# Transformer block with gated linear attention, top-k sparse attention and two feed-forwards

A Trainium2 kernel in Tile, and a series of changes to it. Each change is traced through the code, then its result is given.

The kernel runs a feed-forward, a mixer and a second feed-forward over 1024 tokens, splitting many operands into a high and a low part so that three matmuls stand for one precise product. Weights pass through `Weights`, which keeps `RING = 6` pairs of `whi` and `wlo` tiles and makes them on calls of `need`. In the mixer, Python generators interleave the steps of `gla_pair` (`side`) with projections (`fill`), and `in_order` chains the TensorEngine instructions written inside it. Projections accumulate in the two `pj` slots of `ps_pj`; `stage_split` reads each projection of `dk_items` and `dq_steps` into `og0` and `og1` tiles and stores them to DRAM for `attend`. `gla_pair` takes its output tiles `og` from the same two tags, and for `p == 1 and i == 1` its two `po` tiles come from `pj` as well.

## The inputs

The reference program's inputs, by name, type and shape:

~~~text
x: float32 [1, 1024, 1024]
w_in: float32 [1, 1024, 3672]
w_gla_a2: float32 [1, 16, 256]
b_gla_a: float32 [1, 256]
gla_norm_g: float32 [1, 128]
w_out: float32 [1, 1024, 1024]
ffn1_w_gu: float32 [1, 1024, 5632]
ffn1_w_down: float32 [1, 2816, 1024]
ffn2_w_gu: float32 [1, 1024, 5632]
ffn2_w_down: float32 [1, 2816, 1024]
ln1_g: float32 [1, 1024]
ln1_b: float32 [1, 1024]
ln2_g: float32 [1, 1024]
ln2_b: float32 [1, 1024]
ln3_g: float32 [1, 1024]
ln3_b: float32 [1, 1024]
~~~

## The kernel

This version passes the check below. Parts that the changes do not touch are left out, as marked.

~~~python
from contextlib import ExitStack, contextmanager
import concourse.bass as bass
import concourse.tile as tile
from concourse import mybir
from concourse.masks import make_identity
F32 = mybir.dt.float32
F32R = mybir.dt.float32r
BF16 = mybir.dt.bfloat16
F16 = mybir.dt.float16
I32 = mybir.dt.int32
U8 = mybir.dt.uint8
AF = mybir.ActivationFunctionType
ALU = mybir.AluOpType
PSUM = bass.MemoryType.PSUM
DRAM = bass.MemoryType.DRAM
P = 128
T = 1024
D = 1024
KD = D // P
FF = 2816
NF = FF // P
NB = T // P
HT = T // 2
HP = P // 2
TOPK = 256
ALPHA = 2.0**0.25
LN_EPS = 1e-5
RMS_EPS = 1e-6
NEG = -3.0e38
DROP = -1.0e30
RING = 6
C_GQ, C_GK, C_GV, C_GG, C_GA = 0, 256, 512, 1024, 1536
C_DQ, C_DK, C_DV, C_IQ, C_IK, C_END = 1552, 2064, 2576, 3088, 3600, 3672
R_IW, R_GA = 64, 96
class Weights:
# ... lines 36 to 43 left out
    def add(self, view, loads, clear=False):
        self.descs.append((view, loads, clear))
        return len(self.descs) - 1
    def need(self, first, last, ring=RING):
        top = min(first + ring - 1, len(self.descs) - 1)
        assert last <= top
        while len(self.made) <= top:
            self._make(len(self.made))
# ... lines 52 to 67 left out
    def get(self, i):
        return self.made[i]
    def raw(self, name):
        self.turn += 1
        pool = self.more if self.more and self.turn % 2 else self.pool
        return pool.tile([P, 1024], F32, tag="raw", name=name, bufs=2)
    def pair(self, name):
        return [
            self.pool.tile([P, 1024], F32R, tag=t, name=f"{t}{name}", bufs=RING) for t in ("whi", "wlo")
        ]
    def split(self, dst, src):
        hi, lo = dst
        self.nc.scalar.activation(hi, src, AF.Copy)
        self.nc.vector.tensor_sub(lo, src, hi)
def v_cols(t):
    return t.rearrange("p (k f) -> p k f", k=KD)
def v_rows(t):
    return t.rearrange("p (k f) -> p k f", k=2)
def v_flat(t):
    return t
def whole(v):
    return v
class Block:
    def __init__(self, ctx, tc, aps):
# ... lines 92 to 96 left out
        E = ctx.enter_context
        self.const = E(tc.tile_pool(name="const", bufs=1))
        self.small = E(tc.tile_pool(name="small", bufs=3))
        self.dram = E(tc.tile_pool(name="dram", bufs=1, space=DRAM))
        self.wpool = E(tc.tile_pool(name="wpool", bufs=1))
        self.ps_pj = E(tc.tile_pool(name="ps_pj", bufs=2, space=PSUM))
        self.ps_tp = E(tc.tile_pool(name="ps_tp", bufs=2, space=PSUM))
        self.ident = self.const.tile([P, P], F32, name="ident")
        make_identity(nc, self.ident)
        self.neghalf = self.const.tile([P, 4], F32, name="neghalf")
# ... lines 107 to 114 left out
    def in_order(self, *engines):
        body = self.nc.cur_bb.bb.instructions
        last = body[-1]
        yield
        body = self.nc.cur_bb.bb.instructions
        start = next(k for k in reversed(range(len(body))) if body[k] is last) + 1
        prev = {}
        for i in body[start:]:
            if i.engine in (engines or (mybir.EngineType.PE,)) and i.name not in self.loose:
                if i.engine in prev:
                    self.tc.add_manual_dep(
                        i,
                        prev[i.engine].name,
                        mybir.DependencyInfo(mybir.DependencyClass.NoSync, mybir.DependencyReason.DATA),
                        reason="in_order",
                    )
                prev[i.engine] = i
    @contextmanager
    def any_order(self):
        last = self.nc.cur_bb.bb.instructions[-1]
        yield
        body = self.nc.cur_bb.bb.instructions
        start = next(k for k in reversed(range(len(body))) if body[k] is last) + 1
        self.loose.update(i.name for i in body[start:])
    def uid(self, s):
        self._ntile += 1
        return f"{s}_{self._ntile}"
    def new_half(self, slot, names=("xh", "xl"), shape=(P, KD, HT), dt=F32R):
        return [
            self.xpool.tile(list(shape), dt, tag=f"{s}{slot}", name=self.uid(s), bufs=1) for s in names
        ]
    def new_xT(self, slots=(0, 1)):
        halves = [self.new_half(i) for i in slots]
        return [[h[j] for h in halves] for j in range(2)]
    def split_T(self, src, b, xT, k0=0, k1=KD):
# ... lines 150 to 152 left out
        for g in range(k0, k1, 4):
            pt = self.ps_tp.tile([P, 4, P], F32, tag="tp", name=self.uid("tp"))
# ... lines 155 to 158 left out
    def split_cat(self, c, b, xT):
        self.split_T(c, b, xT, k1=4)
        xh, xl = [x[b // 4][:, 4:8, (b % 4) * P : (b % 4) * P + P] for x in xT]
        dsa = c[:, 512:].rearrange("p (k t) -> p k t", k=4)
        self.nc.scalar.activation(xh, dsa, AF.Copy)
        self.nc.vector.tensor_sub(xl, dsa, xh)
    def rsqrt(self, dst, src, n):
        self.nc.gpsimd.tensor_tensor(dst, src, self.neghalf[:, :n], ALU.pow)
    def bcast_row(self, pool, src, name):
        t = pool.tile([P, D], F32, tag=name, name=self.uid(name), bufs=1)
        self.tc.keep_in_program_order(self.nc.sync.dma_start(t, src.to_broadcast([P, D])))
        return t
    def layer_norm(self, t, g_bc, b_bc, scale=1.0, st=None):
        nc = self.nc
        made = st is not None
        if not made:
            st = self.small.tile([P, 2, 6], F32, tag="st", name=self.uid("st"))
            for c in range(2):
                nc.vector.bn_stats(st[:, c, :], t[:, c * 512 : (c + 1) * 512])
        mv = self.small.tile([P, 2], F32, tag="mv", name=self.uid("mv"))
        nc.vector.bn_aggr(mv, st)
        ve = self.small.tile([P, 1], F32, tag="ve", name=self.uid("ve"))
        nc.vector.tensor_scalar(ve, mv[:, 1:2], LN_EPS / scale**2, None, ALU.add)
        rs = self.small.tile([P, 1], F32, tag="rs", name=self.uid("rs"))
# ... lines 183 to 188 left out
        else:
            nb = self.small.tile([P, 1], F32, tag="nb", name=self.uid("nb"))
# ... lines 191 to 194 left out
    DOWN = (("A11", "11"), ("S2", "T2"), ("A12", "21"), ("S4", "22"), ("S1", "T1"), ("S3", "T3"), ("A22", "T4"))
    def two_sums(self, hl, first, second):
        for i, name in enumerate((first, second)):
            self.sums[name] = [t[:, 4 * i : 4 * i + 4, :] for t in hl]
    def turn_in(self, src, j, name):
        pt = self.ps_tp.tile([P, 4, P], F32, tag="tp", name=self.uid("tp"))
        for k in range(4):
            self.nc.tensor.transpose(pt[:, k, :], src[:, k * P : (k + 1) * P], self.ident)
        self.w.split([t[:, :, j * P : (j + 1) * P] for t in self.sums[name]], pt)
    def feed(self, b, t):
        names = ("12", "22") if b >= NB // 2 else ("11", "21")
        for i, name in enumerate(names):
            self.turn_in(t[:, i * 512 : i * 512 + 512], b % 4, name)
    def quad_raw(self, w_gu, c0, halves=(0, 1)):
        r = []
        for k in halves:
            t = self.w.raw(self.uid("rw")).rearrange("p (k f) -> p k f", k=4)
            self.nc.sync.dma_start(t, w_gu[k * 512 : (k + 1) * 512, c0 : c0 + 256].rearrange("(k p) f -> p k f", p=P))
            r.append(t)
        return r
# ... lines 215 to 222 left out
    def quad_weights(self, r, out):
        G = self.nc.gpsimd
# ... lines 225 to 251 left out
    def bank(self, ps):
        pool, tag, n = ((ps, "y", 2), (ps, "z", 2), (self.ps_pj, "pj", 2))[self.turn % 3]
        self.turn += 1
        return pool.tile([P, HT], F32, tag=tag, name=self.uid("pq"), bufs=n)
    def c_tile(self, cp, name):
        i = self.made_c % sum(n for _, n in cp)
        self.made_c += 1
        pool, n = cp[0] if i < cp[0][1] else cp[1]
        return pool.tile([P, HT], F32, tag="c", name=self.uid(name), bufs=n)
    def quad(self, a, weights, ps, cp):
        nc = self.nc
        V = nc.vector
        def product(left, right):
            bank = self.bank(ps)
            self.product(bank, a[left], right)
            return bank
        def tile(name):
            return self.c_tile(cp, name)
# ... lines 270 to 288 left out
    def gate_up(self, w_gu, first, fills, ps, cp, h_dram, w_down, t_dram):
        nc = self.nc
        V = nc.vector
        def fill(items):
            assert not self.fill
            self.step = 0
            self.fill = list(items)
        def quad(g, i):
            a = {}
            w = self.quad_weights(self.quad_raw(w_gu, i * FF + 2 * g * P), a)
            next(w)
            return self.quad(a, w, ps, cp)
# ... lines 301 to 329 left out
        assert not self.fill
        yield
        store(0, [h[f, c] for f in range(2) for c in "12"], [self.c_tile(cp, "s") for _ in range(3)])
        for g in range(1, NF // 2):
# ... lines 334 to 344 left out
    def down_sums(self, w_down, t_dram, i):
        nc = self.nc
        G = nc.gpsimd
# ... lines 348 to 360 left out
    def down(self, w_down, h_dram, t_dram, ps, load, after_block, after_all=None, ordered=None):
        nc = self.nc
        V = nc.vector
# ... lines 364 to 381 left out
        def upto(n):
            while len(made) < min(n, len(self.DOWN) * ng):
                made.append(prepare(*divmod(len(made), ng)))
        def add(bank, r, m, i):
            hl = made[m * ng + i]
            lh, ll = [x[:, r * P : (r + 1) * P] for x in hl]
            wh, wl = [x[:, HT:] for x in hl]
            for n, (left, right) in enumerate(((lh, wh), (lh, wl), (ll, wh))):
                nc.tensor.matmul(bank, left, right, start=(i == 0 and n == 0), stop=(i == ng - 1 and n == 2))
        def res(c, y):
            V.scalar_tensor_tensor(c, c, 2.0 * ALPHA, y, ALU.mult, ALU.add)
        def inc(c, y):
            V.tensor_add(c, c, y)
        def stat(b, c):
            if b not in stats:
                stats[b] = self.small.tile([P, 2, 6], F32, tag="stats", name=self.uid("st"), bufs=NB)
            V.bn_stats(stats[b][:, c, :], acc[b][:, c * 512 : (c + 1) * 512])
# ... lines 399 to 441 left out
        for m, (name, _) in enumerate(self.DOWN):
            pools = ((self.ps_tp, "tp"), (self.ps_pj, "pj")) if m % 2 else ((ps, "z"), (ps, "y"))
            out = [pool.tile([P, 512], F32, tag=t, name=self.uid("pd"), bufs=2) for pool, t in pools for _ in range(2)]
            ends = range(ng - (tail if m == last else 2), ng)
            pinned = ExitStack()
            if m == last and ordered:
                ordered.enter_context(self.in_order())
                pinned.enter_context(self.in_order(mybir.EngineType.Activation, mybir.EngineType.DVE))
            for grp in (range(0, 2), *([i] for i in range(2, ends[0])), ends):
                upto(m * ng + grp[-1] + 3)
                if grp is ends:
                    while turns and m == last:
                        after_all(*turns.pop(0), acc)
                    pinned.close()
                for r in range(4):
                    for i in grp:
                        add(out[r], r, m, i)
                    if grp is ends:
                        finish(name, r, out[r])
                if m == last and turns:
                    after_all(*turns.pop(0), acc)
                if acc is None:
# ... lines 464 to 467 left out
    def mixer_units(self, w_in, w_out):
        add = self.w.add
        def cols(c0):
            return w_in[:, c0 : c0 + P].rearrange("(k p) f -> p k f", p=P)
# ... lines 472 to 507 left out
        gla_units(1)
        u["dq"] = [add(v_cols, [(whole, cols(C_DQ + t * P))]) for t in range(4)]
        u["out"] = []
        for c in range(2):
# ... lines 512 to 527 left out
    def proj_feat(self, u, i, xT, m=P):
        return list(self.proj_steps(u, i, xT, m))[-1]
    def proj_steps(self, u, i, xT, m=P):
        nc = self.nc
        xh, xl = xT[0][i], xT[1][i]
        wh, wl = self.w.get(u)
        pt = self.ps_pj.tile([P, 512], F32, tag="pj", name=self.uid("pf"))
        for k in range(KD):
            nc.tensor.matmul(pt[:m], wh[:, k, :m], xh[:, k, :], start=(k == 0), stop=False)
            nc.tensor.matmul(pt[:m], wh[:, k, :m], xl[:, k, :], start=False, stop=False)
            nc.tensor.matmul(pt[:m], wl[:, k, :m], xh[:, k, :], start=False, stop=(k == KD - 1))
            yield pt
    def proj_tok(self, u, b, xT):
        return list(self.tok_steps(u, b, xT))[-1]
    def tok_steps(self, u, b, xT):
# ... lines 543 to 545 left out
        pt = self.ps_pj.tile([P, 512], F32, tag="pj", name=self.uid("pt"))
        for k in range(KD):
            wh, wl = self.w.get(u + k // 2)
            nc.tensor.matmul(pt, xh[:, k, cols], wh[:, k % 2, :], start=(k == 0), stop=False)
            nc.tensor.matmul(pt, xh[:, k, cols], wl[:, k % 2, :], start=False, stop=False)
            nc.tensor.matmul(pt, xl[:, k, cols], wh[:, k % 2, :], start=False, stop=(k == KD - 1))
            yield pt
    def index_parts(self, u, xT, ip, mT, between, later):
        nc = self.nc
        ik_hi = ip[0].tile([P, T], F32R, name="ik_hi")
        ik_lo = ip[0].tile([P, T], F32R, name="ik_lo")
        iq = []
        self.w.need(u["m"], u["iq"][3])
        for i in range(2):
            ts = slice(i * HT, (i + 1) * HT)
            iq.append([ip[i].tile([P, HT], F32R, name=f"iq{i}{h}") for h in range(8)])
# ... lines 562 to 579 left out
            for _ in between:
                pass
            if i == 0:
                yield
                between = later.pop()((ik_hi, ik_lo, iq))
        yield ik_hi, ik_lo, iq
    def index_weights(self, mT, wI, half):
        nc = self.nc
        pw = self.ps_tp.tile([P, 4, 32], F32, tag="tp", name=self.uid("pw"))
# ... lines 589 to 594 left out
    def index_scores(self, b, parts, wI, ip, sp, ps, scores):
# ... lines 596 to 598 left out
        sc = scores[b] = sp.tile([P, n], F32, name=f"score{b}")
        w = n if n <= 512 else n // 2
        for c0 in range(0, n, w):
            for h in range(8):
                pt = ps[h % 2].tile([P, 512], F32, tag="ps", name=self.uid("ps"))
# ... lines 604 to 606 left out
                r = ip.tile([P, 512], F32, tag="relu", name=self.uid("relu"), bufs=2)
# ... lines 608 to 614 left out
                if h == 3:
                    yield
            yield
        nc.gpsimd.memset(sc[0:64, n - 64 : n], NEG)
    def search_keys(self, scores, keep, sp, tp):
        nc = self.nc
        V = nc.vector
        turn = sp.tile([P, 32], I32, name="turn")
        for i in range(31):
            nc.gpsimd.memset(turn[:, i : i + 1], (1 << i) | (1 << i >> 1))
        nc.gpsimd.memset(turn[:, 31:32], 1 << 30)
        V.tensor_scalar(turn[:, 31:32], turn[:, 31:32], -1, None, ALU.bitwise_xor)
        state = []
        for gi, grp in enumerate(((2, 3, 4, 5), (6,), (7,))):
            s = {"blocks": grp, "act": gi >= 1, "id": gi, "n": (grp[-1] + 1) * P}
            t = keep.tile([P, 3, len(grp)], I32, name=f"search{gi}")
            s.update((k, t[:, j, :]) for j, k in enumerate(("ge", "thr", "cnt")))
            state.append(s)
        def count(s, value):
            count = s["cnt"].bitcast(F32)
            for j, b in enumerate(s["blocks"]):
                n = (b + 1) * P
                thr = s["thr"].bitcast(F32)[:, j : j + 1]
                cnt = count[:, j : j + 1]
                if s["act"]:
                    junk = tp.tile([P, 2 * T], BF16, tag="work", name=self.uid("junk"), bufs=1)
                    nc.scalar.activation(junk[:, :n], scores[b], AF.Sign, bias=thr, scale=-1.0, accum_out=cnt)
                else:
                    junk = sp.tile([P, s["n"]], U8, tag=f"junk{s['id']}", name=self.uid("junk"), bufs=1)
                    V.tensor_scalar(junk[:, :n], scores[b], thr, None, ALU.is_ge, ALU.add, accum_out=cnt)
            if s["act"]:
                V.tensor_scalar(s["ge"], count, float(s["n"] - 2 * TOPK + 1), value, ALU.is_le, ALU.mult)
            else:
                V.tensor_scalar(s["ge"], count, TOPK - 0.5, value, ALU.is_ge, ALU.mult)
        for s in state:
            V.memset(s["thr"], 0)
        for s in state:
            count(s, -1.0)
            V.tensor_scalar(s["thr"], s["ge"], turn[:, 31:32], None, ALU.bitwise_xor)
        for p in range(30, -1, -1):
            for s in state:
                count(s, float(1 << p))
                xor = (ALU.bitwise_xor, ALU.bitwise_xor)
                if len(s["blocks"]) == 1:
                    V.tensor_scalar(s["thr"], s["thr"], turn[:, p : p + 1], s["ge"], *xor)
                else:
                    V.scalar_tensor_tensor(s["thr"], s["thr"], turn[:, p : p + 1], s["ge"], *xor)
        found = {}
        for s in state:
            for j, b in enumerate(s["blocks"]):
                found[b] = (s["thr"].bitcast(F32)[:, j : j + 1], s["act"])
        return found
    def keep_keys(self, b, score, found, one, big):
        V = self.nc.vector
        n = (b + 1) * P
        tau, act = found
        if act:
            self.next_above(tau, score, n, big)
        work = big().bitcast(F16).rearrange("p (c w) -> p c w", c=2)
        eq, cum = work[:, 0, :n], work[:, 1, :n]
        above = self.small.tile([P, 1], F32, tag="mx", name=self.uid("above"))
        V.tensor_scalar(cum, score, tau, None, ALU.is_gt, ALU.add, accum_out=above)
        V.tensor_scalar(eq, score, tau, None, ALU.is_equal)
        left = self.small.tile([P, 1], F32, tag="nm", name=self.uid("left"))
        V.tensor_scalar(left, above, -1.0, float(TOPK), ALU.mult, ALU.add)
        V.tensor_tensor_scan(cum, one.to_broadcast([P, n]), eq, 0.0, ALU.mult, ALU.add)
        V.scalar_tensor_tensor(eq, cum, left, eq, ALU.is_le, ALU.mult)
        V.tensor_scalar(cum, score, tau, None, ALU.is_gt)
        V.tensor_add(eq, eq, cum)
        bias = score.bitcast(BF16)[:, :n]
        V.tensor_scalar(bias, eq, -1.0, -DROP, ALU.add, ALU.mult)
        return bias
    def next_above(self, tau, score, n, big):
        V = self.nc.vector
        drop = big()
        cnt = self.small.tile([P, 1], F32, tag="mx", name=self.uid("na_cnt"))
        V.tensor_scalar(drop[:, :n], score, tau, None, ALU.is_gt, ALU.add, accum_out=cnt)
        V.tensor_scalar(drop[:, :n], score, tau, -NEG, ALU.is_le, ALU.mult)
        low = self.small.tile([P, 1], F32, tag="nm", name=self.uid("na_low"))
# ... lines 694 to 703 left out
        more = self.small.tile([P, 1], I32, tag="more", name=self.uid("na_more"), bufs=1)
        V.tensor_scalar(more, cnt, TOPK - 0.5, None, ALU.is_ge)
        V.copy_predicated(tau, more, low)
    def gla_masks(self, pool):
        nc = self.nc
        V = nc.vector
        col = pool.tile([P, P], I32, name="mcol")
        row = pool.tile([P, P], I32, name="mrow")
# ... lines 712 to 715 left out
        for s in range(6):
            L = 1 << s
            a = pool.tile([P, HP // L, L], I32, tag=f"ma{s % 2}", name=self.uid("ma"), bufs=1)
# ... lines 719 to 721 left out
            masks[L] = self.const.tile([P, HP // L, L], U8, name=f"mask{L}")
            V.tensor_scalar(masks[L], a, 1, None, ALU.is_equal)
        return masks
    def gla_pair(self, p, g, gp, go, sgp, ps, masks, consts, o_dram):
        nc = self.nc
        V = nc.vector
        mT, wa2, ba, ones, heads, kz, qz, qe = consts
        bT = gp.tile([P, T], F32, tag="bT", name=self.uid("bT"), bufs=1)
        az = [gp.tile([P, HT], F32, tag="ee", name=self.uid("az"), bufs=2) for _ in range(2)]
        mz = kz
        for i in range(2):
            pz = ps[0].tile([P, 512], F32, tag="ps", name=self.uid("pz"))
# ... lines 734 to 745 left out
        for i in range(2):
            nc.scalar.activation(az[i], az[i], AF.Ln, bias=1.0)
            V.tensor_sub(mz[i], mz[i], az[i])
            for b in range(4):
# ... lines 750 to 756 left out
                )
        yield
        gq, gk, gv, gg = g[p]
        states = [None]
        ebl = gp.tile([P, NB], F32, tag="ebl", name=self.uid("ebl"), bufs=2)
        nc.scalar.activation(ebl, bT.rearrange("p (b t) -> p b t", t=P)[:, :, P - 1], AF.Exp, scale=1.0 / 16)
        def turned_keys(i):
# ... lines 764 to 767 left out
            else:
                el = gp.tile([P, HT], F32, tag="ee", name=self.uid("el"), bufs=2)
# ... lines 770 to 773 left out
            pk = self.ps_tp.tile([P, 4, P], F32, tag="tp", name=self.uid("pk"))
            for j in range(4):
                nc.tensor.transpose(pk[:, j, :], ke[:, j * P : (j + 1) * P], self.ident)
            if not p:
                kt = gp.tile([P, 4, P], F32, tag="ee", name=self.uid("kt"), bufs=2)
            nc.scalar.activation(kt, pk, AF.Copy)
            return kt
        def states_of(i, kt):
            last = NB - 1 - 4 * i
            pkv = self.ps_tp.tile([P, 4, P], F32, tag="tp", name=self.uid("pkv"))
# ... lines 784 to 790 left out
            for j in range(min(4, last)):
                b = 4 * i + j
                new = gp.tile([P, P], F32, tag="state", name=self.uid("state"), bufs=5)
# ... lines 794 to 798 left out
        for i in range(2):
            ts = slice(i * HT, (i + 1) * HT)
            if not p:
                kt = turned_keys(i)
                yield
                states_of(i, kt)
                yield
            at = go.tile([P, 4, 2, P], F32, tag="at", name=self.uid("at"), bufs=1)
            for step, L in enumerate((0, 64, 32, 16, 8, 4, 2, 1)):
                if p and L == 4:
                    kt = turned_keys(i)
                if L == 8:
                    eb = gp.tile([P, HT], F32, tag="ee", name=self.uid("eb"), bufs=2)
# ... lines 812 to 814 left out
                if L == 0:
                    qk = kz[1]
                    nc.gpsimd.tensor_mul(qk, gk[:, ts], gq[:, ts])
                    pd = ps[0].tile([P, 8], F32, tag="ps", name=self.uid("pd"))
# ... lines 819 to 826 left out
                    )
                    yield
                    continue
                n = HT // (2 * L)
                ee = gp.tile([P, HT], F32, tag="ee", name=self.uid("ee"), bufs=2)
# ... lines 832 to 842 left out
                pa = [t.tile([P, 4, HP], F32, tag="ps", name=self.uid("pa")) for t in ps]
# ... lines 844 to 854 left out
                for h in range(2):
                    if L == HP:
                        nc.scalar.activation(at[:HP, :, h, HP:], pa[h][:HP], AF.Copy)
                    else:
# ... lines 859 to 862 left out
                        )
                if p and L == 2:
                    states_of(i, kt)
                yield
            if p == 1 and i == 1:
                po = [self.ps_pj.tile([P, 4, P], F32, tag="pj", name=self.uid("po")) for _ in range(2)]
            else:
                po = [t.tile([P, 4, P], F32, tag="ps", name=self.uid("po")) for t in ps]
            for j in range(4):
# ... lines 872 to 879 left out
                if j % 2:
                    yield
            for h in range(2):
                ss = go.tile([P, 4], F32, tag="ss", name=self.uid("ss"), bufs=2)
                og = sgp.tile([P, 4, P], F32, tag=f"og{h}", name=self.uid("og"))
                sq = go.tile([P, P], BF16, tag="sq", name=self.uid("sq"), bufs=1)
# ... lines 886 to 888 left out
                rs = go.tile([P, 4], F32, tag="grs", name=self.uid("grs"), bufs=2)
# ... lines 890 to 902 left out
                )
                yield
    def load_q(self, b, q_dram, tiles):
        nc = self.nc
# ... lines 907 to 916 left out
    def attend(self, kst, vt, bias, q_dram, qp, ep, tp, rp, ps, begin, end):
        nc = self.nc
        V = nc.vector
        sums, es, ets, out = {}, {}, {}, {}
        def logits(x):
# ... lines 922 to 927 left out
            if h == 0:
                sums[b] = tp.tile([P, 8], F32, tag="sm", name=self.uid("sm"), bufs=2)
# ... lines 930 to 932 left out
            pl = ps.tile([P, 2, 512], F32, tag="lg", name=self.uid("lg"), bufs=2)
# ... lines 934 to 938 left out
            e = ep[x % 3].tile([P, T], F32, tag="e", name=self.uid("e"), bufs=1)
            mx = self.small.tile([P, 1], F32, tag="mx", name=self.uid("mx"))
# ... lines 941 to 950 left out
            nm = self.small.tile([P, 1], F32, tag="nm", name=self.uid("nm"))
# ... lines 952 to 954 left out
        def turned(x):
# ... lines 956 to 958 left out
            for g in range(0, b + 1, 4):
                m = min(4, b + 1 - g)
                pt = self.ps_tp.tile([P, 4, P], F32, tag="tp", name=self.uid("tpe"))
                for i in range(m):
                    nc.tensor.transpose(pt[:, i, :], e[:, (g + i) * P : (g + i + 1) * P], self.ident)
                et = tp.tile([P, 4, P], F32, tag="et", name=self.uid("et"), bufs=4)
# ... lines 965 to 969 left out
        def values(p):
            b, q = divmod(p, 4)
            if q == 0:
                out[b] = self.ps_pj.tile([P, 4, P], F32, tag="pj", name=self.uid("pv"))
# ... lines 974 to 984 left out
        def divided(b, cat):
            dsa = cat[:, 512:].rearrange("p (k t) -> p k t", k=4)
            V.tensor_copy(dsa, out.pop(b))
            rc = rp.tile([P, 8], F32, tag="rc", name=self.uid("rc"), bufs=2)
            V.reciprocal(rc, sums.pop(b))
            rb = self.ps_tp.tile([P, 4, P], F32, tag="tp", name=self.uid("rb"))
# ... lines 991 to 996 left out
        with self.in_order():
            for x in range(3):
                logits(x)
            for p in range(4 * NB):
                b, q = divmod(p, 4)
                if q == 0:
                    cat = begin(b)
                    if b + 1 < NB and b + 1 not in self.q_tiles:
                        self.load_q(b + 1, q_dram, qp[(b + 1) % 2])
                turned(2 * p)
# ... lines 1007 to 1014 left out
    def run(self):
        nc, tc, a = self.nc, self.tc, self.a
        x, out = a["x"], a["out"]
        w_in, w_out = a["w_in"][0], a["w_out"][0]
        um = self.mixer_units(w_in, w_out)
        self.w.spare = range(um["gvg", 0], um["out"][0] + 4)
        x1_dram = self.dram.tile([T, D], F32, name="x1_dram")
        og_dram = self.dram.tile([T, 512], F32, name="og_dram")
        q_dram, k_dram = [
            [[self.dram.tile([512, HT], F32, name=f"{t}_{s}{i}") for s in ("hi", "lo")] for i in range(2)]
            for t in ("q", "k")
        ]
        dv_dram = [self.dram.tile([HT, 512], F32, name=f"dv_dram{i}") for i in range(2)]
        with tc.tile_pool(name="masks", bufs=1, reuse_waits="tile") as mkp:
            masks = self.gla_masks(mkp)
        h_dram = [
            [self.dram.tile([7, P, HT], F32, name=f"h{n}_dram{g}") for g in range(NF // 2)] for n in range(2)
        ]
        t_dram = [
            [self.dram.tile([2, P, D], F32, name=f"t{n}_dram{g}") for g in range(NF // 2)] for n in range(2)
        ]
        x2_dram = self.dram.tile([T, D], F32, name="x2_dram")
        firsts, seconds = range(NB // 2), range(NB // 2, NB)
        def front(n, first, blocks, held, left, ps, early, fed):
            V, G = nc.vector, nc.gpsimd
            def t(b, half):
                return blocks[b][:, half * 512 : half * 512 + 512]
            def turned(j, name):
                src = {"T1": (j, 0), "T3": (j + 4, 0), "T2": (j + 4, 1), "T4": (j, 1)}
                src.update({"21": (j, 1), "12": (j + 4, 0), "22": (j + 4, 1)})
                def item():
# ... lines 1046 to 1050 left out
                    if (j, name) == (0, "T1"):
                        held.pop().close()
                        pool = left.enter_context(tc.tile_pool(name=f"t1_{n}", bufs=1, reuse_waits="tile"))
                        self.sums["T1"] = [pool.tile([P, 4, HT], F32R, name=f"t1{p}_{n}") for p in ("h", "l")]
                    self.turn_in(t(*src[name]), j, name)
                    if (j, name) == (3, "T4"):
                        held.pop().close()
                        cp.append((left.enter_context(tc.tile_pool(name=f"prod{n}", bufs=1, reuse_waits="tile")), 8))
                return item
            def spread(at, gap, items):
                return [(at + int(gap * i), turned(*item)) for i, item in enumerate(items)]
            cp = [(left.enter_context(tc.tile_pool(name=f"early{n}", bufs=1, reuse_waits="tile")), 6)]
            self.made_c = 0
# ... lines 1064 to 1078 left out
        def back(n, ps, src, norm, after_block, *more):
            kept, st = ExitStack(), ExitStack()
            pools = {
                t: x.enter_context(tc.tile_pool(name=f"{t}{n}", bufs=1, side="right", reuse_waits="tile"))
# ... lines 1083 to 1085 left out
            def load():
                acc = [pools["acc_a" if b < 4 else "acc_b"].tile([P, D], F32, name=f"acc{n}_{b}") for b in range(NB)]
                for b in range(NB):
                    nc.sync.dma_start(acc[b], src[b * P : (b + 1) * P, :])
                ln.extend(self.bcast_row(pools["ln"], a[f"{norm}_{t}"], f"{t}_bc") for t in ("g", "b"))
                return acc, [pools["u"].tile([P, HT], F32, name=f"u{n}_{r}") for r in range(4)]
# ... lines 1092 to 1096 left out
        def two_pools(name):
            held, tiles = [], {}
            for which, bs in (("first", firsts), ("second", seconds)):
                held.append(ExitStack())
                pool = held[-1].enter_context(tc.tile_pool(name=f"{name}_{which}", bufs=1, side="right", reuse_waits="tile"))
                tiles.update((b, pool.tile([P, D], F32, name=f"{name}{b}")) for b in bs)
            return held, tiles
        def half_pair(pool, name):
            return [pool.tile([P, KD, HT], F32R, name=f"{name}{p}") for p in ("h", "l")]
        def more_raw(n):
            st = ExitStack()
            st.callback(lambda: setattr(self.w, "more", None))
            self.w.more = st.enter_context(tc.tile_pool(name=f"raw{n}", bufs=1, side="right", reuse_waits="tile"))
            return st
# ... lines 1111 to 1113 left out
        ps_ff = ff_stack.enter_context(tc.tile_pool(name="ps_ff1", bufs=1, space=PSUM, reuse_waits="tile"))
        with ExitStack() as st:
            xp = st.enter_context(tc.tile_pool(name="sums1", bufs=1, reuse_waits="tile"))
# ... lines 1117 to 1134 left out
            for _ in work:
                pass
        xp_stack = ExitStack()
        self.xpool = xp_stack.enter_context(tc.tile_pool(name="xpool", bufs=1, reuse_waits="tile"))
        x1T = self.new_xT()
        def norm1(b, acc, ln, st):
            self.layer_norm(acc[b], *ln, scale=0.5, st=st)
            nc.sync.dma_start(x1_dram[b * P : (b + 1) * P, :], acc[b])
        ordered = ExitStack()
        rest, kept = back(1, ps_ff, x[0], "ln1", norm1, lambda b, k, acc: self.split_T(acc[b], b, x1T, k, k + 4), ordered)
        ff_stack.close()
        cat_stack = ExitStack()
        with ExitStack() as s2:
            bp = s2.enter_context(tc.tile_pool(name="bias", bufs=1, reuse_waits="tile"))
            sp = bp
            bias = {b: bp.tile([P, (b + 1) * P], BF16, name=f"bias{b}") for b in range(TOPK // P)}
            one = bp.tile([P, 1], F16, name="one")
# ... lines 1152 to 1155 left out
            with ExitStack() as s3:
                mp = s3.enter_context(tc.tile_pool(name="mix", bufs=1, reuse_waits="tile"))
                ps = [
                    s3.enter_context(tc.tile_pool(name=f"ps_mix{i}", bufs=2, space=PSUM, reuse_waits="tile"))
                    for i in range(2)
                ]
                mT = mp.tile([P, T], F32, name="mT")
                wa2 = mp.tile([P, 256], F32, name="wa2")
                nc.sync.dma_start(wa2[R_GA : R_GA + 16, :], a["w_gla_a2"][0])
                ba = mp.tile([P, 2], F32, name="ba")
                nc.sync.dma_start(ba, a["b_gla_a"][0].rearrange("(t p) -> p t", p=P))
                gn = mp.tile([P, P], F32, name="gn")
                nc.sync.dma_start(gn, a["gla_norm_g"].to_broadcast([P, P]))
                ones = mp.tile([P, 1], F32, name="onesf")
                nc.gpsimd.memset(ones, 1.0)
                s4 = ExitStack()
                ip = [s4.enter_context(tc.tile_pool(name="idx0", bufs=1, reuse_waits="tile"))]
                rest, acc = rest
                def turned():
                    for b in range(4, NB):
                        rest[b - 4]()
                        if b > 4:
                            self.split_T(acc[b - 1], b - 1, x1T)
                        yield
                    self.split_T(acc[b], b, x1T)
                scores, later = {}, []
                parts = self.index_parts(um, x1T, ip, mT, turned(), later)
                next(parts)
                kept.close()
                raw_stack.close()
                ip += [s4.enter_context(tc.tile_pool(name=f"idx{i}", bufs=1, reuse_waits="tile")) for i in (1, 2)]
                wI = ip[2].tile([P, NB, 8], F32, name="wI")
                def early(parts):
                    self.index_weights(mT, wI, 0)
                    for b in range(TOPK // P, 4):
                        yield from self.index_scores(b, parts, wI, ip[2], sp, ps, scores)
                later.append(early)
                parts = next(parts)
                ordered.close()
                gqk = s3.enter_context(tc.tile_pool(name="gqk", bufs=1, side="right", reuse_waits="tile"))
                sgp = s3.enter_context(tc.tile_pool(name="stage", bufs=2, side="right", reuse_waits="tile"))
                def stage_split(pt, dst, t, i):
                    part = [sgp.tile([P, 512], F32R, tag=f"og{j}", name=self.uid("part")) for j in range(2)]
                    nc.scalar.activation(part[0], pt, AF.Copy)
                    nc.vector.tensor_sub(part[1], pt, part[0])
                    for j in range(2):
                        nc.sync.dma_start(dst[i][j][t * P : (t + 1) * P, :], part[j].bitcast(F32))
                def dk_items():
                    for t, u in enumerate(um["dk"]):
                        self.w.need(u, u)
                        for i in range(2):
                            stage_split(self.proj_feat(u, i, x1T), k_dram, t, i)
                            yield
                tkp = s3.enter_context(tc.tile_pool(name="search", bufs=1, side="right", reuse_waits="tile"))
                with s4:
                    self.index_weights(mT, wI, 1)
                    side = dk_items()
                    for b in range(4, NB):
                        for _ in range(2):
                            next(side)
                        for _ in self.index_scores(b, parts, wI, ip[2], sp, ps, scores):
                            pass
                tp = s3.enter_context(tc.tile_pool(name="topk", bufs=1, reuse_waits="tile"))
                gp = s3.enter_context(tc.tile_pool(name="gla", bufs=1, reuse_waits="tile"))
                go = s3.enter_context(tc.tile_pool(name="gla_out", bufs=1, reuse_waits="tile"))
                qz = [gp.tile([P, HT // 2], F32, name=f"qz{j}") for j in range(2)]
                kz = [gp.tile([P, HT], F32, name=f"kz{j}") for j in range(2)]
                heads = gp.tile([P, 2], F32, name="heads")
# ... lines 1224 to 1226 left out
                qe = [go.tile([P, HT], F32, name=f"qe{h}") for h in range(2)]
# ... lines 1228 to 1231 left out
                def gla_items(p):
                    gq = gqk.tile([P, T], F32, tag="gq", name=f"gq{p}", bufs=1)
                    gk = gqk.tile([P, T], F32, tag="gk", name=f"gk{p}", bufs=1)
                    for dst, u, sc in ((gq, um["gq", p], 0.125), (gk, um["gk", p], 1.0)):
                        self.w.need(u, u)
                        for i in range(2):
                            pt = self.proj_feat(u, i, x1T)
                            nc.scalar.activation(dst[:, i * HT : (i + 1) * HT], pt, AF.Copy, scale=sc)
                            yield
                    gv = go.tile([P, NB, 256], F32, tag="gv", name=f"gv{p}", bufs=1)
                    gg = go.tile([P, NB, 256], F32, tag="gg", name=f"gg{p}", bufs=1)
                    g_in[p] = (gq, gk, gv, gg)
                    u = um["gvg", p]
                    self.w.need(u, u + 3)
                    for b in range(NB):
                        for pt in self.tok_steps(u, b, x1T):
                            yield
                        nc.scalar.activation(gv[:, b, :], pt[:, 0:256], AF.Copy)
                        nc.scalar.activation(gg[:, b, :], pt[:, 256:512], AF.Copy)
                    nc.scalar.activation(gg, gg, AF.Silu)
                    for b in range(0, NB, 2):
                        gv2 = gg[:, b : b + 2, :].rearrange("p b (h f) -> p (b h) f", h=2)
                        (nc.vector if p else nc.gpsimd).tensor_mul(gv2, gv2, gn.unsqueeze(1).to_broadcast([P, 4, P]))
                def dv_items():
                    u = um["dv"]
                    self.w.need(u, u + 3)
                    for b in range(NB):
                        st = sgp.tile([P, 512], F32, tag="og0", name=self.uid("stage"))
                        nc.scalar.activation(st, self.proj_tok(u, b, x1T), AF.Copy)
                        nc.sync.dma_start(dv_dram[b // 4][b % 4 * P : (b % 4 + 1) * P, :], st)
                        yield
                def dq_steps():
                    for i in range(2):
                        for t, u in enumerate(um["dq"]):
                            for pt in self.proj_steps(u, i, x1T):
                                yield
                            stage_split(pt, q_dram, t, i)
                def gla(p):
                    return self.gla_pair(p, g_in, gp, go, sgp, ps, masks, consts, og_dram)
                for _ in gla_items(0):
                    pass
                self.interleave(dv_items(), gla(0), 3)
                items = gla_items(1)
# ... lines 1275 to 1277 left out
                next(side)
                def fill():
                    yield from items
                    self.w.need(um["dq"][0], um["dq"][3])
                    yield from dq_steps()
                fill = fill()
                with self.in_order():
                    next(fill)
                    for n in (7,) * 8 + (8, 0, 0, 0) + (6,) * 8:
                        next(side)
                        for _ in range(n):
                            next(fill)
                    for _ in fill:
                        pass
                    for _ in side:
                        pass
                found = self.search_keys(scores, bp, tkp, tp)
                for b in scores:
                    bias[b] = self.keep_keys(
                        b, scores[b], found[b], one, lambda: tp.tile([P, T], F32, tag="work", name=self.uid("keep"), bufs=1)
                    )
            vp0 = cat_stack.enter_context(tc.tile_pool(name="att_v0", bufs=1, side="right", reuse_waits="tile"))
            catp = cat_stack.enter_context(tc.tile_pool(name="cat", bufs=4, side="right", reuse_waits="tile"))
            q0, e0, e1, tp, q1, e2, vp, rp = [
                s2.enter_context(tc.tile_pool(name=n, bufs=1, reuse_waits="tile"))
# ... lines 1303 to 1307 left out
            for i, pool in enumerate((q0, q1)):
                qq = pool.tile([P, 8, P], F32R, name=f"qq{i}")
                ql = pool.tile([P, 2, 4, P], F32R, name=f"ql{i}")
# ... lines 1311 to 1314 left out
            vt = [p.tile([P, 4, 512], F32, name=f"vt{i}") for i, p in enumerate((vp0, vp))]
# ... lines 1316 to 1326 left out
            with tc.tile_pool(name="ps_att", bufs=1, space=PSUM, reuse_waits="tile") as ps:
                def begin(b):
                    c = catp.tile([P, D], F32, tag="cat", name=self.uid("cat"))
                    cat.append(c)
                    nc.sync.dma_start(c[:, 0:512], og_dram[b * P : (b + 1) * P, :])
                    if b == 1:
                        load_keys(1)
                    return c
                def end(b, c):
                    if b < 4:
                        self.split_cat(c, b, [[c0[0]], [c0[1]]])
                    if 0 < b < 5:
                        if b == 1:
                            self.w.need(um["out"][0], um["out"][0] + 3)
                        half = x1_dram[(b - 1) * P : b * P, 0:512]
                        xh = scores[NB - 1][:, 512:]
                        nc.sync.dma_start(xh, half)
                        pt = self.proj_tok(um["out"][0], b - 1, [[c0[0]], [c0[1]]])
                        nc.vector.scalar_tensor_tensor(xh, xh, ALPHA, pt, ALU.mult, ALU.add)
                        nc.sync.dma_start(half, xh)
                self.attend(kst, vt, bias, q_dram, qp, ep, tp, rp, ps, begin, end)
        with ExitStack() as st, ExitStack() as ff_stack:
            xp = st.enter_context(tc.tile_pool(name="sums2", bufs=1, reuse_waits="tile"))
            ln_stack = ExitStack()
            lp = ln_stack.enter_context(tc.tile_pool(name="ln2", bufs=1, reuse_waits="tile"))
# ... lines 1352 to 1354 left out
            catT = [[c0[j], c1[j]] for j in range(2)]
            u = um["out"][0]
            self.w.need(u, u + 3)
            for b in range(4, NB):
                self.split_cat(cat[b], b, catT)
                half = x1_dram[b * P : (b + 1) * P, 0:512]
                xh = lp.tile([P, 512], F32, tag="xh", name=self.uid("x1h"), bufs=2)
# ... lines 1362 to 1368 left out
            for b in range(NB):
                nc.sync.dma_start(acc[b], x1_dram[b * P : (b + 1) * P, :])
            u = um["out"][1]
            self.w.need(u, u + 3)
            raw = [self.quad_raw(a["ffn2_w_gu"][0], c) for c in (0, FF)]
            first = [self.plain_weights(raw[0])]
            self.two_sums(half_pair(xp, "b2_"), "11", "21")
            self.turn = 0
            ps_ff = ff_stack.enter_context(tc.tile_pool(name="ps_ff2", bufs=1, space=PSUM, reuse_waits="tile"))
# ... lines 1378 to 1393 left out
            for _ in work:
                pass
            st.close()
            xp_stack.close()
            def norm2(b, acc, ln, st):
                self.layer_norm(acc[b], *ln, scale=0.5, st=st)
                for c in range(2):
                    cs = slice(c * 512, (c + 1) * 512)
                    nc.sync.dma_start(out[0, b * P : (b + 1) * P, cs], acc[b][:, cs])
            back(2, ps_ff, x2_dram, "ln3", norm2)[1].close()
            raw_stack.close()
    def interleave(self, main, side, n, rest=True):
        for _ in main:
            for _ in range(n):
                next(side, None)
        if rest:
            for _ in side:
                pass
INS = [
    "x",
# ... lines 1414 to 1429 left out
def emit(tc, aps):
    with ExitStack() as ctx:
        Block(ctx, tc, aps).run()
def kernel(**inputs):
# ... lines 1434 to 1438 left out
    for name in INS:
        arr = np.ascontiguousarray(inputs[name])
        arrays[f"in_{name}_dram"] = arr
        aps[name] = nc.dram_tensor(
            f"in_{name}_dram", arr.shape, mybir.dt.from_np(arr.dtype), kind="ExternalInput"
        ).ap()
    aps["out"] = nc.dram_tensor("out_0_dram", (1, T, D), F32, kind="ExternalOutput").ap()
# ... lines 1446 to 1450 left out
~~~

## The check

Each version is built for the chip and then run in the instruction-level simulator with its race detector on. The run must end, and the outputs must be finite and agree with the reference within bounds. A version can fail by a data race (a PSUM bank conflict among them), a semaphore race, a deadlock, NaN or inf, wrong values, a read of memory that it has not written, or a refusal by the build. The simulator fills memory that was never written with NaN and refuses most reads of bytes that still belong to an earlier tile. Tile gives a tile its slot at its first write; tiles of one tag take their slots in the order in which the code first writes them, while other ready work may be reordered; a deadlock over slots is found when the kernel is built.

## Change 1, to the kernel above

~~~diff
--- before.py
+++ after.py
@@ -1263,9 +1263,13 @@
                 def dq_steps():
                     for i in range(2):
                         for t, u in enumerate(um["dq"]):
-                            for pt in self.proj_steps(u, i, x1T):
-                                yield
+                            for k, pt in enumerate(self.proj_steps(u, i, x1T)):
+                                if i == 0 and t < 2 and k == 3:
+                                    self.w.need(um["dq"][t + 2], um["dq"][t + 2], 1)
+                                if k < KD - 1:
+                                    yield
                             stage_split(pt, q_dram, t, i)
+                            yield
                 def gla(p):
                     return self.gla_pair(p, g_in, gp, go, sgp, ps, masks, consts, og_dram)
                 for _ in gla_items(0):
~~~

In `dq_steps`, `stage_split` is now called before a projection's last `yield` instead of after it, and the first two projections of half 0 call `self.w.need` for the unit two ahead, with a ring of 1. Two things are to be checked: whether any `whi` and `wlo` slots this call takes can be freed, and whether `og0` and `og1` slots are taken in an order `gla_pair` can follow.

`fill` calls `self.w.need(um["dq"][0], um["dq"][3])` before `dq_steps` starts. `assert last <= top` and `while len(self.made) <= top` leave every unit through `um["dq"][3]` made. The new call passes `um["dq"][2]` or `um["dq"][3]` with a ring of 1, so its `top` is that index. `len(self.made)` is already larger, the loop body never runs, and no `whi` or `wlo` slot is taken or has to be freed.

`next(fill)` is the fifth step of `gla_items(1)`, which sets `g_in[p]` for round one. Half 0's `og` tiles come in rounds 11 and 12, after 1 + 56 + 8 = 65 draws: 64 token steps and one of `dq_steps`. `dq_steps` has made no `stage_split` call by then. All eight calls follow, each after its `stop` matmul, and `for _ in fill` ends before `for _ in side` reaches half 1's `og`.

Code order is therefore half 0, eight pairs of parts, half 1. Half 0's `po` uses tag `ps`; half 1's takes `pj` once all eight projections have readers. Every wait points backwards.

Verdict: it passes the check.

Result: the version passed the check.

## Change 2, to the kernel above

~~~diff
--- before.py
+++ after.py
@@ -1287,10 +1287,10 @@
                         next(side)
                         for _ in range(n):
                             next(fill)
-                    for _ in fill:
-                        pass
                     for _ in side:
                         pass
+                for _ in fill:
+                    pass
                 found = self.search_keys(scores, bp, tkp, tp)
                 for b in scores:
                     bias[b] = self.keep_keys(
~~~

The loop that drains `fill` moves after the loop that drains `side` and out of the `in_order` block. Two things are to be checked: whether both `po` tiles can get `pj` slots given where `fill` stands when `side` is drained, and whether the `dq_steps` matmuls and `stage_split` calls left for the later drain keep their operands and slots without the `in_order` edges.

The loop draws 1 + 56 + 8 + 48 = 113 steps. `next(fill)` is the fifth step of `gla_items(1)`, which sets `g_in[p]` for round one, so 64 draws are token steps and 49 belong to `dq_steps`: six projections and one step of the seventh. Twenty rounds leave `side` with half 1's `po` and `og` loops. The seventh `pt` holds one of two `pj` slots until `stage_split` reads it, `po[0]` takes the other, and `po[1]` has none.

The later matmuls keep their operands: the `dq` weights are made and `x1T` keeps its slots until its last reader. Without `in_order` edges they can finish the sum. `stage_split` cannot follow them, because its `part[0]` has tag `og0` and half 1's `og` of that tag now comes earlier in the code.

That `og` needs the `for j in range(4)` loop that fills both `po` tiles, where TensorEngine work is chained. So `po[1]` waits for the `pt`, the `pt` for `stage_split`, `stage_split` for `og`, and `og` for `po[1]`. The build deadlocks.

Verdict: it deadlocks.

Result: the version deadlocked.

~~~text
DeadlockException: Deadlock detected!
Tile po_1080_8734 (needed by I-8736, InstMatmult from kernel.py::876) is waiting for a slot of tag 'pj' of pool 'ps_pj' (bufs=2); all of that tag's slots are held by pf_1078_8729, po_1079_8733.
Tile lg_1325_9627 (needed by I-9628, InstMatmult from kernel.py::937) is waiting for a slot of tag 'lg' of pool 'ps_att' (bufs=2); all of that tag's slots are held by lg_1317_9609, lg_1321_9618.
Tile rw_1829_11670 (needed by I-11671, InstDMACopy from kernel.py::212) is waiting for a slot of tag 'raw' of pool 'wpool' (bufs=2); all of that tag's slots are held by raw34_9961, raw36_11662.
[cut]
~~~

## Change 3, to the kernel above

~~~diff
--- before.py
+++ after.py
@@ -1283,14 +1283,14 @@
                 fill = fill()
                 with self.in_order():
                     next(fill)
-                    for n in (7,) * 8 + (8, 0, 0, 0) + (6,) * 8:
+                    for n in (7,) * 8 + (8, 0, 0, 0) + (7,) * 7 + (6,):
                         next(side)
                         for _ in range(n):
                             next(fill)
-                    for _ in fill:
-                        pass
                     for _ in side:
                         pass
+                for _ in fill:
+                    pass
                 found = self.search_keys(scores, bp, tkp, tp)
                 for b in scores:
                     bias[b] = self.keep_keys(
~~~

The last eight rounds draw seven steps of `fill` each, six in the final one, and the rest of `fill` is drained after `side`, outside `in_order`. Two things are to be checked: whether the `og0` and `og1` tiles of `gla_pair` and `stage_split` get slots in code order, and whether every `pj` tile begun before the `po` tiles can be finished and read in time for them.

The draws are 1 + 56 + 8 + 49 + 6 = 120. `next(fill)` is the fifth step of `gla_items(1)`, the one that sets `g_in[p]`, so 64 are token steps and 56 = 7 × 8 are `dq_steps`. `fill` stands at the seventh projection's eighth yield. `stage_split(pt, q_dram, t, i)` is written after the inner loop, so `dq_steps` has made only six calls. Draining `side` brings half 1's `og0` and `og1` next; the seventh call's parts follow them. Each part must be first written after the `og` tile of its own tag.

The seventh `pt` has all its 24 matmuls but no reader yet, so it keeps one of the two `pj` slots. `po[0]` takes the other.

`po[1]` then waits for the seventh `pt`. That `pt` waits for `stage_split`, whose `part[0]` waits its turn behind `og0`. `og0` comes from the `for j in range(4)` loop that fills both `po` tiles, and `in_order` holds that loop at `po[1]`'s first matmul. The circle is closed, and the build deadlocks.

Verdict: it deadlocks.

Result: the version deadlocked.

~~~text
DeadlockException: Deadlock detected!
Tile po_1080_8755 (needed by I-8757, InstMatmult from kernel.py::876) is waiting for a slot of tag 'pj' of pool 'ps_pj' (bufs=2); all of that tag's slots are held by pf_1075_8711, po_1079_8754.
Tile lg_1325_9627 (needed by I-9628, InstMatmult from kernel.py::937) is waiting for a slot of tag 'lg' of pool 'ps_att' (bufs=2); all of that tag's slots are held by lg_1317_9609, lg_1321_9618.
Tile rw_1829_11670 (needed by I-11671, InstDMACopy from kernel.py::212) is waiting for a slot of tag 'raw' of pool 'wpool' (bufs=2); all of that tag's slots are held by raw34_9961, raw36_11662.
[cut]
~~~

## Change 4, on top of change 1

~~~diff
--- before.py
+++ after.py
@@ -1264,8 +1264,6 @@
                     for i in range(2):
                         for t, u in enumerate(um["dq"]):
                             for k, pt in enumerate(self.proj_steps(u, i, x1T)):
-                                if i == 0 and t < 2 and k == 3:
-                                    self.w.need(um["dq"][t + 2], um["dq"][t + 2], 1)
                                 if k < KD - 1:
                                     yield
                             stage_split(pt, q_dram, t, i)
@@ -1287,14 +1285,14 @@
                 fill = fill()
                 with self.in_order():
                     next(fill)
-                    for n in (7,) * 8 + (8, 0, 0, 0) + (6,) * 8:
+                    for n in (7,) * 8 + (8, 0, 0, 0) + (7,) * 7 + (6,):
                         next(side)
                         for _ in range(n):
                             next(fill)
-                    for _ in fill:
-                        pass
                     for _ in side:
                         pass
+                for _ in fill:
+                    pass
                 found = self.search_keys(scores, bp, tkp, tp)
                 for b in scores:
                     bias[b] = self.keep_keys(
~~~

The extra `self.w.need` call goes, the last eight rounds draw seven steps of `fill` each except a final six, and `fill` is drained after `side`, outside `in_order`. Two things are to be checked: whether `fill` stands at a point that leaves `po` its two `pj` slots, and whether the remaining `self.w.need` makes all `dq` weights before `proj_steps` reads them.

The draws are 1 + 56 + 8 + 49 + 6 = 120. `next(fill)` is the fifth step of `gla_items(1)`, which sets `g_in[p]`, so 64 are token steps and 56 = 7 × 8 are `dq_steps`. In the version it starts from, a projection's eighth step runs the `stop` matmul, then `stage_split`, then `yield`. Seven projections thus have their readers ahead of half 1's `og` in code order, and the eighth is not begun. Both `pj` slots come free, and `po[0]` and `po[1]` take them. The eighth `pt` follows in `pj` order, its parts follow those `og` tiles, and nothing in `gla_pair` waits for either.

`u["dq"]` holds four consecutive indices from `add`. `self.w.need(um["dq"][0], um["dq"][3])` runs before `yield from dq_steps()` with `RING = 6`, so `top` covers the fourth and all are made; the removed call made none. The next `need` printed, for `um["out"][0]`, comes in `end`, after the drain. The eighth projection therefore finds its `whi` and `wlo`, and `x1T` is still open.

Verdict: it passes the check.

Result: the version passed the check.

## Change 5, on top of change 4

~~~diff
--- before.py
+++ after.py
@@ -1285,7 +1285,7 @@
                 fill = fill()
                 with self.in_order():
                     next(fill)
-                    for n in (7,) * 8 + (8, 0, 0, 0) + (7,) * 7 + (6,):
+                    for n in (7,) * 8 + (8, 0, 0, 0) + (7,) * 7 + (9,):
                         next(side)
                         for _ in range(n):
                             next(fill)
~~~

The final round of the interleaving loop draws nine steps of `fill` instead of six before the rest of `side` is drained. Two things are to be checked: whether `fill` still has nine steps to give in that round, and whether the `pj` tiles that `dq_steps` has begun by then can release their slots so that both `po` tiles are first written.

`next(fill)` is the fifth step of `gla_items(1)`, which sets `g_in[p]` for round one. From there `fill` has 64 token steps and 8 × 8 = 64 steps of `dq_steps`, 128 in all. The loop now draws 1 + 56 + 8 + 49 + 9 = 123. Five steps remain, so the final round's nine `next(fill)` calls all succeed.

Of those draws 123 − 64 = 59 = 56 + 3 are in `dq_steps`. Seven projections are finished and passed to `stage_split`; the eighth has written its `pt` in three steps. Its five other steps and its `stage_split` come after `side`. One of the two `pj` slots is that `pt`, `po[0]` takes the second, and `po[1]` needs a third.

The five steps are outside `in_order` and can complete the sum, but `stage_split` writes an `og0` tile that follows half 1's `og0` in the code. That `og0` needs the `for j in range(4)` loop, which `in_order` stops at `po[1]`'s first matmul. `po[1]` waits for the `pt`, and the `pt` for `po[1]`: a deadlock at build.

Verdict: it deadlocks.

Result: the version deadlocked.

~~~text
DeadlockException: Deadlock detected!
Tile po_1083_8771 (needed by I-8773, InstMatmult from kernel.py::876) is waiting for a slot of tag 'pj' of pool 'ps_pj' (bufs=2); all of that tag's slots are held by pf_1081_8760, po_1082_8770.
Tile lg_1325_9627 (needed by I-9628, InstMatmult from kernel.py::937) is waiting for a slot of tag 'lg' of pool 'ps_att' (bufs=2); all of that tag's slots are held by lg_1317_9609, lg_1321_9618.
Tile rw_1831_11674 (needed by I-11675, InstDMACopy from kernel.py::212) is waiting for a slot of tag 'raw' of pool 'wpool' (bufs=2); all of that tag's slots are held by raw36_11662, rw_1829_11670.
If the tiles on a line above must be live at the same time, raise bufs= for their tag or give some of them another tag.
  line 1448, in kernel: with tile.TileContext(nc, schedule_with_timeline_sim=True) as tc:
~~~
